# Token-mixing block with gated heads, then sixteen routed experts

A Trainium2 kernel in raw Bass, and a series of changes to it. Each change is traced through the code, then its result is given.

The kernel streams dense weights through a four-slot ring: ScalarE makes a high part, VectorE the remainder, and TensorE sums three products per pair in PSUM and counts finished chunks in `chunk_used`. After the dense phases VectorE normalises `x2` into `h2`, computes router affinities, and picks `CAP` = 64 tokens per expert through the `f_chain` sequence. ScalarE, Pool and VectorE split `h2` into two bf16 parts and a rest, which TensorE gathers with one-hot matrices. Sixteen expert turns follow, each with 24 weight loads through a six-slot ring, and Pool adds the scattered results to `x2`. SBUF buffers sit at fixed offsets and share bytes between phases, so semaphore waits must keep one phase's data apart from the next.

## The inputs

The reference program's inputs, by name, type and shape:

~~~text
x: float32 [1, 512, 2048]
norm1_g: float32 [1, 2048]
w_in: float32 [1, 2048, 9232]
b_if: float32 [1, 4, 4]
mh_g: float32 [1, 1024]
w_a: float32 [1, 1024, 2048]
w_b: float32 [1, 1024, 2048]
w_out: float32 [1, 2048, 2048]
norm2_g: float32 [1, 2048]
w_router: float32 [1, 2048, 16]
w1: float32 [1, 16, 2048, 1024]
w3: float32 [1, 16, 2048, 1024]
w2: float32 [1, 16, 1024, 2048]
final_g: float32 [2048]
~~~

## The kernel

This version passes the check below. Parts that the changes do not touch are left out, as marked.

~~~python
from contextlib import ExitStack
import numpy as np
import concourse.bass as bass
from concourse import mybir
ACT = mybir.ActivationFunctionType
ALU = mybir.AluOpType
F32 = mybir.dt.float32
F32R = mybir.dt.float32r
BF16 = mybir.dt.bfloat16
AXX = mybir.AxisListType.X
ds = bass.ds
P = 128
SEQ, D = 512, 2048
NT, KD = SEQ // P, D // P
H, DH = 4, 256
DM = H * DH
KM = DM // P
N_GATE = 4 * H
E, CAP, FE = 16, 64, 1024
KF = FE // P
EPS = 1e-6
NB = 512
COL_Q, COL_K, COL_V, COL_O, COL_U = (DM * i for i in range(5))
COL_IF = 5 * DM
COL_GA = COL_IF + N_GATE
COL_GB = COL_GA + D
MASKED = -1e30
DENSE_RING, DENSE_AHEAD = 4, 3
C_ID, C_IOTA, C_PAIR, C_SELI, C_SELF, C_MASK, C_SELROW = 0, 128, 256, 320, 384, 448, 1472
C_END = C_SELROW + 8 * P
def shape_constants():
# ... lines 32 to 43 left out
    c[:, C_MASK:C_MASK + NB] = np.tile(later, (1, NT))
    c[:, C_MASK + NB:C_MASK + 2 * NB] = np.tile(later.T, (1, NT))
# ... lines 46 to 50 left out
def build(nc, x, norm1_g, w_in, b_if, mh_g, w_a, w_b, w_out, norm2_g, w_router, w1, w3, w2, final_g,
# ... lines 52 to 54 left out
    KB = 1024
    BASE = 16512
    def sb(name, kb, shape, dt=F32):
        return nc.alloc_sbuf_tensor_at(name, shape, dt, offset=BASE + int(kb * KB))
    def sem(name):
        return ctx.enter_context(nc.semaphore(name))
# ... lines 61 to 92 left out
    r_g16 = sb("r_g16", 140.5, [N_GATE, NB])
    r_ones = sb("r_ones", 142.5, [64, NB])
    r_1 = sb("r_1", 144.5, [64, NB])
    r_2 = sb("r_2", 146.5, [64, NB])
    r_b = sb("r_b", 148.5, [64, NB])
    r_m = sb("r_m", 150.5, [64, NB])
    r_a = sb("r_a", 152.5, [64, NB])
    hm = sb("hm", 188, [P, KM, NB])
    merged = sb("merged", 108, [P, KD, NB])
    bh = sb("bh", 140, [P, KM, NB], F32R)
    bl = sb("bl", 156, [P, KM, NB], F32R)
    sig = sb("sig", 172, [P, 4, NB])
    x2 = sb("x2", 140, [P, NT, D])
    x2t = sb("x2t", 108, [P, KD, NB])
    gain = sb("gain", 76, [P, D])
    h2 = sb("h2", 12, [P, NT, D])
    logit = sb("logit", 5.75, [P, NT, E])
    work = sb("work", 88, [E, NB])
    picked = sb("picked", 90, [E, NB])
    place = sb("place", 86, [E, NB])
    e_ones = sb("e_ones", 3.75, [E, NB])
    top8 = sb("top8", 84, [E, 8])
    h2_parts = sb("h2_parts", 108, [P, NT, 2, D], BF16)
    h2_rest = sb("h2_rest", 92, [P, NT, D], BF16)
    aff = sb("aff", 204, [P, NT, E + 1])
    slot = sb("slot", 204.5, [P, NT, E + 1])
    gate = sb("gate", 205, [P, 1])
    stat = sb("stat", 205.25, [P, 48])
    ring_at = (172, 180, 188, 196, 28, 36)
    eraw = [sb(f"eraw{s}", kb, [P, D]) for s, kb in enumerate(ring_at)]
    elo = [sb(f"elo{s}", kb, [P, D], F32R) for s, kb in enumerate(ring_at)]
    ehi = sb("ehi", 44, [P, 3, D], F32R)
    act_s = sb("act_s", 68, [P, NB])
    onehot = sb("onehot", 70, [P, NT, P])
    onehot_b = sb("onehot_b", 72, [P, NT, CAP], BF16)
    h_f = sb("h_f", 73, [P, NB])
    xg = sb("xg", 76, [P, KD, P], F32R)
    ab = sb("ab", 84, [P, FE])
    hx = sb("hx", 88, [P, KF, P], F32R)
    onehot_t = sb("onehot_t", 1.75, [P, NB], F32R)
    scattered = sb("scattered", 5.75, [P, 2, NB])
    yh = sb("yh", 12, [P, D], F32R)
    yl = sb("yl", 20, [P, D], F32R)
    fgain = sb("fgain", 44, [P, D])
    junk_g = sb("junk_g", 60, [P, D])
    ps = ctx.enter_context(nc.psum_tensor("ps", [P, 8, NB], F32))
    ident = cst[:, C_ID:C_ID + P]
    iota = cst[:, C_IOTA:C_IOTA + P]
    pair_sum = cst[:, C_PAIR:C_PAIR + CAP]
    g1_col = small[:, 0:16]
    g2_col = small[:, 64:80]
    ss2_parts = small[:, 80:96]
    mh_col = small[:, 16:24]
# ... lines 146 to 155 left out
    def row_chunk(w, k, col, g):
        width = (w.shape[1] - col) // NB * NB
        block = w[k * P:(k + 2) * P, col:col + width].rearrange("(k p) (g n) -> p g k n", p=P, n=NB)
        return block[:, ds(g, 1)].rearrange("p g k n -> p (g k) n")
    A_N, C_N, D_N, E_N = 12, 32, 12, 16
    A_IT, C_IT, D_IT, E_IT = 2, 2, 4, 2
# ... lines 162 to 166 left out
    DENSE = E0 + E_N * E_IT
# ... lines 168 to 222 left out
    E_CH = 24
    RING, E_HI = len(eraw), 3
    @block.sync
    def _(sp):
        def load(n0, per, i, j, src, slots=1):
            n = n0 + j
            if n >= 4 and slots:
                sp.wait_ge(chunk_used, i * per + (n - 4 + slots))
            sp.dma_start(raw[:, n % 4], src).then_inc(raw_in[n % 4], 16)
        sp.dma_start(cst[:, 0:C_MASK], consts[:, 0:C_MASK]).then_inc(ident_in, 16)
        sp.wait_ge(x_in[1], 16)
        for j in range(4):
            load(A0, 0, 0, j, row_chunk(w_in, 2 * j, COL_U, 0))
        sp.dma_start(cst[:, C_MASK:C_END], consts[:, C_MASK:C_END]).then_inc(tables_in, 16)
        for i in range(A_IT):
            for j in range(4 if i == 0 else 0, 8):
# ... lines 239 to 260 left out
        def load_expert(n, c, used=True):
            if used:
                sp.wait_ge(echunk_used, n * E_CH + (c - RING + 1))
            if c < 16:
                w = w1 if c < 8 else w3
                k = 2 * (c % 8)
                src = w[ds(n, 1), k * P:(k + 2) * P, :].rearrange("e (k p) n -> p (e k) n", p=P)
                dst = eraw[c % RING].rearrange("p (k n) -> p k n", k=2)
            else:
                k = c - 16
                src = w2[ds(n, 1), k * P:(k + 1) * P, :].rearrange("e p n -> p (e n)")
                dst = eraw[c % RING][:]
            sp.dma_start(dst, src).then_inc(eraw_in[c % RING], 16)
        for c in range(E_CH):
            if c == 0:
                sp.wait_ge(merged_ready, 2 * D_IT)
            if c == 4:
                sp.wait_ge(rest_p_ready, 2)
            load_expert(0, c, used=c >= RING)
        with sp.Fori(2, E + 1) as turn:
            for c in range(E_CH):
                load_expert(turn - 1, c)
        for t in range(NT):
            sp.wait_ge(fin_ready, t + 1)
            sp.dma_start(out[t * P:(t + 1) * P, :], x2[:, t]).then_inc(out_written, 16)
        sp.wait_ge(out_written, 16 * NT)
    @block.scalar
    def _(act):
        copy = ACT.Copy
        def split_hi(n0, per, i, j):
            n = n0 + j
            act.wait_ge(raw_in[n % DENSE_RING], i * (per // DENSE_RING * 16) + 16 * (n // DENSE_RING + 1))
            if n >= DENSE_RING:
                act.wait_ge(chunk_used, i * per + (n - DENSE_RING + 1))
            act.activation(hi[:, n % DENSE_RING], raw[:, n % DENSE_RING], copy).then_inc(hi_ready, 1)
        for t in range(NT):
            act.dma_start(xin[:, t], x[t * P:(t + 1) * P, :]).then_inc(x_in[t], 16)
# ... lines 298 to 309 left out
        for k in range(KD):
            act.wait_ge(xt_mm, k + 1)
            act.activation(xh[:, k], ps[:, k % 8], copy, scale=g1_col[:, k:k + 1]).then_inc(xh_ready, 1)
            if k >= KD - DENSE_AHEAD - 1 and k < KD - 1:
                split_hi(A0, 0, 0, k - (KD - DENSE_AHEAD - 1))
        act.wait_ge(dft_in, 16)
        act.wait_ge(ss1_ready, NT)
        act.activation(dft_hi[:], dft_raw[:], copy).then_inc(dft_hi_ready, 1)
        act.activation(wif_h[:], wif[:], copy).then_inc(wif_hi_ready, 1)
        for i in range(A_IT):
            for j in range(A_N):
# ... lines 321 to 331 left out
                if i == 1 and j == 6:
                    act.wait_ge(rows_t, 1)
                    act.activation(a_col[:], ps[:, 7, 0:256].rearrange("p (t c) -> p t c", t=NT),
                                   copy).then_inc(cols_ready, 1)
                    act.activation(em_col[:], ps[:, 7, 256:512].rearrange("p (t c) -> p t c", t=NT), ACT.Exp,
                                   scale=-1.0).then_inc(cols_ready, 1)
                if j == 7:
                    act.wait_ge(chunk_used, A0 + i * A_N + 8)
                    for m in range(4):
                        act.activation(uh[:, m], ps[:, m], copy).then_inc(uh_ready, 1)
                    for b in range(8):
                        act.wait_ge(v_mm, 8 * i + b + 1)
                        act.activation(vh[:, b % 4, b // 4], ps[:, (4 + b) % 8], copy).then_inc(vh_ready, 1)
                if j == 11:
                    act.wait_ge(chunk_used, A0 + (i + 1) * A_N)
                    for m in range(2):
                        act.activation(uf[:, 4 * i + m], ps[:, 4 + m], copy).then_inc(uf_act, 1)
        def decay_weights(i, hh, ss):
            act.wait_ge(diag_ready, i * 4 + (2 * hh + 2))
# ... lines 351 to 363 left out
        def head_squares(i, hh, ts):
            for t in ts:
                act.wait_ge(pv_out, i * 8 + (4 * hh + t + 1))
                if t or hh:
                    act.wait_ge(ssh_ready, i * 8 + (4 * hh + t))
                act.activation(junk_h[:], hcomb[:, t], ACT.Square, scale=DH ** -0.5,
                               accum_out=ssh[:, t:t + 1]).then_inc(ssh_ready, 1)
        with act.Fori(0, C_IT) as i:
            for j in range(C_N):
                split_hi(C0, C_N, i, j + DENSE_AHEAD)
                if j == 7:
                    act.wait_ge(chunk_used, i * C_N + (C0 + 8))
                    for m in range(2):
                        act.activation(k_t[:, m], ps[:, 4 + m], copy).then_inc(kq_act, 1)
                if j == 15:
                    act.wait_ge(chunk_used, i * C_N + (C0 + 16))
                    for m in range(2):
                        act.activation(q_t[:, m], ps[:, m], copy).then_inc(kq_act, 1)
                if j in (17, 18):
                    decay_weights(i, 0, (0, 1) if j == 17 else (2, 3))
                if j == 23:
                    act.wait_ge(chunk_used, i * C_N + (C0 + 24))
                    for t in range(2):
                        act.activation(v_aug[:, t, :, 0:DH], ps[:, 4 + t].rearrange("p (h d) -> p h d", h=2),
                                       copy).then_inc(v_act, 1)
                if j in (24, 25):
                    head_squares(i, 0, (0, 1) if j == 24 else (2, 3))
# ... lines 391 to 394 left out
                if j == 31:
                    act.wait_ge(chunk_used, i * C_N + (C0 + 32))
                    for m in range(4):
                        act.activation(o_t[:, m], ps[:, 4 + m], ACT.Tanh, scale=0.5).then_inc(o_tanh, 1)
        for half, base in ((0, D0), (1, D2)):
            src = hm if half else uf
            if half:
                act.wait_ge(chunk_used, D2)
            else:
                act.wait_ge(mh_scaled, 1)
# ... lines 405 to 411 left out
            def gated_group(i, merge_from=None):
                for j in range(D_N):
                    split_hi(base, D_N, i, j + DENSE_AHEAD)
                    if j == 7:
                        act.wait_ge(chunk_used, i * D_N + (base + 8))
                        if half or not isinstance(i, int):
                            act.wait_ge(merged_ready, i + D_IT * half)
                        for m in range(4):
                            act.activation(sig[:, m], ps[:, m], ACT.Tanh, scale=0.5).then_inc(sig_tanh, 1)
                    if j >= 8 and merge_from is not None:
                        for k in range(3 * (j - 8), 3 * (j - 7)):
                            act.activation(xh[:, k], merged[:, k], copy).then_inc(mh_ready, 1)
            if half == 0:
                gated_group(0)
# ... lines 426 to 432 left out
        for k in range(12, KD):
            act.activation(xh[:, k], merged[:, k], copy).then_inc(mh_ready, 1)
        act.wait_ge(chunk_used, E0)
        for t in range(NT):
            act.dma_start(x2[:, t], x[t * P:(t + 1) * P, :]).then_inc(x2_in, 16)
        act.dma_start(wif[:], w_router.rearrange("(k p) n -> p k n", p=P)).then_inc(wr_in, 16)
        def squares(g):
            act.wait_ge(x2_ready, 4 * g + 4)
            for t in range(NT):
                n = 4 * g + t
                if n:
                    act.wait_ge(sq2_ready, n)
                act.activation(junk_f[:], x2[:, t, g * NB:(g + 1) * NB], ACT.Square,
                               accum_out=ss2_parts[:, n:n + 1]).then_inc(sq2_ready, 1)
        def transposed_act(g):
            for c in range(2):
                act.wait_ge(x2t_mm, 4 * g + c + 1)
                act.activation(x2t[:, 4 * g + c], ps[:, 4 * (g % 2) + c], copy).then_inc(x2t_act, 1)
        for g in range(4):
            for j in range(8):
                if 8 * g + j < 4 * 8 - DENSE_AHEAD:
                    split_hi(E0, 0, 0, 8 * g + j + DENSE_AHEAD)
                if g and j == 1:
                    squares(g - 1)
                if g and j == 3:
                    transposed_act(g - 1)
        act.wait_ge(chunk_used, DENSE)
        act.dma_start(gain[:], norm2_g[0:1, :].partition_broadcast(P)).then_inc(gain_in, 16)
        squares(3)
        transposed_act(3)
        for t in range(2):
            act.wait_ge(h2_ready, t + 1)
            if t == 0:
                act.wait_ge(logit_mm, 4)
            act.activation(h2_parts[:, t, 0], h2[:, t], copy).then_inc(part1_ready, 1)
        for t in range(NT):
            act.wait_ge(negmax_ready, 1)
            act.activation(logit[:, t], logit[:, t], ACT.Exp, bias=stat[:, 8 + t:9 + t],
                           accum_out=stat[:, 12 + t:13 + t]).then_inc(expl_ready, 1)
        for t in range(2, NT):
            act.wait_ge(h2_ready, t + 1)
            act.activation(h2_parts[:, t, 0], h2[:, t], copy).then_inc(part1_ready, 1)
        for t in range(NT):
            act.wait_ge(rem1_ready, t + 1)
            act.activation(h2_parts[:, t, 1], h2[:, t], copy).then_inc(part2_ready, 1)
        def split_ehi(n, c, first=False):
            act.wait_ge(eraw_in[c % RING], n * (E_CH // RING * 16) + 16 * (c // RING + 1))
            if not first:
                act.wait_ge(echunk_used, n * E_CH + (c - E_HI + 1))
            act.activation(ehi[:, c % E_HI], eraw[c % RING][:], copy).then_inc(ehi_ready, 1)
        def gathered_hi(n, half):
            act.wait_ge(gather_mm, 2 * n + (half + 1))
            act.activation(xg[:, 8 * half:8 * half + 8, 0:CAP], ps[:, half].rearrange("p (k n) -> p k n", k=8),
                           copy).then_inc(xgh_ready, 1)
        def onehot_bf16(n):
            act.wait_ge(onehot_ready, n + 1)
            act.activation(onehot_b[:], onehot[:, :, 0:CAP], copy).then_inc(onehot_b_ready, 1)
        act.wait_ge(logit_mm, 4)
        for c in range(E_HI):
            split_ehi(0, c, True)
        onehot_bf16(0)
        gathered_hi(0, 0)
        gathered_hi(0, 1)
        def expert(n, last):
            for c in range(E_CH):
                if c and not (last and c > E_CH - E_HI):
                    split_ehi(n, c + E_HI - 1)
                if 2 <= c <= 9:
                    for blk in (2 * c - 4, 2 * c - 3):
                        act.wait_ge(sc_out_mm, n * 16 + (blk + 1))
                        act.wait_ge(acc_ready, n * 16 + (blk - 1 + 2))
                        act.activation(scattered[:, blk % 2], ps[:, 4 + blk % 4], copy).then_inc(scat_out, 1)
                if c == 15:
                    act.wait_ge(echunk_used, n * E_CH + 16)
                    for b in range(2):
                        act.activation(ab[:, b * NB:(b + 1) * NB], ps[:, 2 + b], copy).then_inc(b_out, 1)
                    onehot_bf16(n + 1)
                    act.wait_ge(h_ready, n + 1)
                    act.activation(hx[:, :, 0:CAP], h_f[:].rearrange("p (k n) -> p k n", k=KF),
                                   copy).then_inc(hh_ready, 1)
                if c == 7:
                    act.wait_ge(echunk_used, n * E_CH + 8)
                    for b in range(2):
                        act.activation(ab[:, b * NB:(b + 1) * NB], ps[:, b], copy).then_inc(a_out, 1)
                if c == 9:
                    act.wait_ge(at_mm, n + 1)
                    act.activation(act_s[:], ps[:, 0], ACT.Tanh, scale=0.5).then_inc(a_tanh, 1)
                if c == 13:
                    act.wait_ge(onehot_t_mm, n + 1)
                    act.activation(onehot_t[:], ps[:, 1], copy).then_inc(onehot_t_ready, 1)
                if c == 19:
                    gathered_hi(n + 1, 0)
                if c == 22:
                    gathered_hi(n + 1, 1)
                if c == 23:
                    act.wait_ge(echunk_used, n * E_CH + E_CH)
                    act.wait_ge(gate_ready, n + 1)
                    for b in range(4):
                        act.activation(yh[:, b * NB:(b + 1) * NB], ps[:, 4 + b], copy,
                                       scale=gate[:, 0:1]).then_inc(yh_ready, 1)
        with act.Fori(0, E - 1) as n:
            expert(n, False)
# ... lines 535 to 544 left out
    def _(pool):
# ... lines 546 to 553 left out
            pool.tensor_tensor(rs1[:, t:t + 1], rs1[:, t:t + 1], neg_half[:, 0:1], ALU.pow).then_inc(rs1_ready, 1)
        pool.wait_ge(dft_lo_ready, 1)
        pool.wait_ge(ul_ready, 4 * A_IT)
        pool.wait_ge(chunk_used, C0)
        pool.memset(v_aug[:, :, :, DH:DH + 1], 1.0).then_inc(ones_ready, 1)
        with pool.Fori(0, C_IT) as i:
            for hh in range(2):
                pool.wait_ge(ssh_ready, i * 8 + 4 * hh + 4)
                pool.tensor_tensor(rsh, ssh, eps4, ALU.add).then_inc(rsh_mid, 1)
                pool.wait_ge(rsh_mid, i * 2 + (hh + 1))
                pool.tensor_tensor(rsh, rsh, neg_half, ALU.pow).then_inc(rsh_ready, 1)
        pool.wait_ge(ss2_ready, 1)
        pool.tensor_scalar(stat[:, 4:8], stat[:, 0:4], 1.0 / D, EPS, ALU.mult, ALU.add).then_inc(rs2_mid, 1)
        pool.wait_ge(rs2_mid, 1)
        pool.tensor_tensor(stat[:, 4:8], stat[:, 4:8], neg_half, ALU.pow).then_inc(rs2_ready, 1)
        for t in range(NT):
            pool.wait_ge(part1_ready, t + 1)
            pool.tensor_tensor(h2[:, t], h2[:, t], h2_parts[:, t, 0], ALU.subtract).then_inc(rem1_ready, 1)
        for t in range(2, NT):
            pool.wait_ge(part2_ready, t + 1)
            pool.tensor_tensor(h2_rest[:, t], h2[:, t], h2_parts[:, t, 1], ALU.subtract).then_inc(rest_p_ready, 1)
        pool.wait_ge(rest_ready, 2)
        pool.memset(yh[:].bitcast(F32), 0.0).then_inc(yh_ready, 4)
        pool.memset(yl[:].bitcast(F32), 0.0).then_inc(yl_ready, 4)
        pool.wait_ge(aff_t_mm, 1)
        pool.memset(onehot_t[:].bitcast(F32), 0.0).then_inc(onehot_t_ready, 1)
        pool.wait_ge(x2_ready, 16)
        pool.sem_inc(acc_ready, 2)
        with pool.Fori(0, E) as n:
            for blk in range(16):
                t, b = blk // 4, blk % 4
                pool.wait_ge(scat_out, n * 16 + (blk + 1))
                dst = x2[:, t, b * NB:(b + 1) * NB]
                pool.tensor_tensor(dst, dst, scattered[:, blk % 2], ALU.add).then_inc(acc_ready, 1)
        for t in range(NT):
            pool.wait_ge(ss3_ready, t + 1)
            pool.tensor_scalar(stat[:, 4 + t:5 + t], stat[:, t:t + 1], 1.0 / D, EPS, ALU.mult,
                               ALU.add).then_inc(rs3_mid, 1)
            pool.wait_ge(rs3_mid, t + 1)
            pool.tensor_tensor(stat[:, 4 + t:5 + t], stat[:, 4 + t:5 + t], neg_half[:, 0:1],
                               ALU.pow).then_inc(rs3_ready, 1)
    @block.vector
    def _(dve):
        def split_lo(n0, per, i, j):
            n = n0 + j
            dve.wait_ge(hi_ready, i * per + (n + 1))
            at = n % DENSE_RING
            dve.tensor_tensor(lo[:, at], raw[:, at], hi[:, at].bitcast(F32),
                              ALU.subtract).then_inc(lo_ready, 1)
# ... lines 603 to 637 left out
        for i in range(A_IT):
            for j in range(A_N):
# ... lines 640 to 651 left out
                if j == 11:
                    dve.wait_ge(chunk_used, A0 + (i + 1) * A_N)
                    for m in range(2, 4):
                        dve.tensor_copy(uf[:, 4 * i + m], ps[:, 4 + m]).then_inc(uf_dve, 1)
        dve.wait_ge(tables_in, 16)
        def mask_diagonal(i, hh):
            for d in range(2):
                dve.wait_ge(bc_mm, i * 4 + (2 * hh + d + 1))
                dve.tensor_tensor(diag[:, d], ps[:, d], cst[:, C_MASK + d * NB:C_MASK + (d + 1) * NB],
                                  ALU.add).then_inc(diag_ready, 1)
# ... lines 662 to 696 left out
        def head_norm(i, hh):
            dve.wait_ge(rsh_ready, i * 2 + (hh + 1))
            for t in range(NT):
                dve.tensor_scalar(hcomb[:, t], hcomb[:, t], rsh[:, t:t + 1], None, ALU.mult).then_inc(hn_ready, 1)
            dve.wait_ge(hn_t, i * 2 + (hh + 1))
            for c in range(2):
                dve.tensor_copy(hm[:, ds(i * 4 + (2 * hh + c), 1)].rearrange("p a b -> p (a b)"),
                                ps[:, c]).then_inc(hm_out, 1)
        with dve.Fori(0, C_IT) as i:
            for j in range(C_N):
                split_lo(C0, C_N, i, j + DENSE_AHEAD)
                if j == 7:
                    dve.wait_ge(chunk_used, i * C_N + (C0 + 8))
                    for m in range(2, 4):
                        dve.tensor_copy(k_t[:, m], ps[:, 4 + m]).then_inc(kq_dve, 1)
                    dve.tensor_copy(sel_pair[:].rearrange("p a b -> p (a b)"),
                                    cst[0:64, ds(i * 4 * P + C_SELROW, 4 * P)]).then_inc(sel_ready, 1)
                if j == 15:
                    dve.wait_ge(chunk_used, i * C_N + (C0 + 16))
                    for m in range(2, 4):
                        dve.tensor_copy(q_t[:, m], ps[:, m]).then_inc(kq_dve, 1)
# ... lines 718 to 720 left out
                if j == 23:
                    dve.wait_ge(chunk_used, i * C_N + (C0 + 24))
                    for t in range(2, 4):
                        dve.tensor_copy(v_aug[:, t, :, 0:DH],
# ... lines 725 to 744 left out
        def merged_lo(ks):
            for k in ks:
                dve.wait_ge(mh_ready, k + 1)
                dve.tensor_tensor(xl[:, k], merged[:, k], xh[:, k].bitcast(F32), ALU.subtract).then_inc(ml_ready, 1)
        for half, base in ((0, D0), (1, D2)):
# ... lines 750 to 755 left out
            def merge_group(i, merge_from=None):
                for j in range(D_N):
# ... lines 758 to 760 left out
                    if j == 11:
                        dve.wait_ge(chunk_used, i * D_N + (base + D_N))
                        for m in range(4):
                            dve.wait_ge(sig_tanh, i * 4 + (4 * D_IT * half + m + 1))
# ... lines 765 to 781 left out
        def add_out(g):
            dve.wait_ge(chunk_used, E0 + 8 * (g + 1))
            if g == 0:
                dve.wait_ge(x2_in, 16 * NT)
            for t in range(NT):
                dst = x2[:, t, g * NB:(g + 1) * NB]
                dve.tensor_tensor(dst, dst, ps[:, 4 * (g % 2) + t], ALU.add).then_inc(x2_ready, 1)
        def transposed_dve(g):
            for c in range(2, 4):
                dve.wait_ge(x2t_mm, 4 * g + c + 1)
                dve.tensor_copy(x2t[:, 4 * g + c], ps[:, 4 * (g % 2) + c]).then_inc(x2t_dve, 1)
        def add_logits(g):
            dve.wait_ge(logit_mm, g + 1)
            part = ps[:, 4 * (g % 2), 0:NT * E].rearrange("p (t e) -> p t e", t=NT)
            if g == 0:
                dve.tensor_copy(logit[:], part).then_inc(logit_added, 1)
            else:
                dve.wait_ge(logit_added, g)
                dve.tensor_tensor(logit[:], logit[:], part, ALU.add).then_inc(logit_added, 1)
# ... lines 801 to 819 left out
                          ALU.add).then_inc(ss2_ready, 1)
        transposed_dve(3)
        def normed(t):
            dve.scalar_tensor_tensor(h2[:, t], x2[:, t], stat[:, 4 + t:5 + t], gain[:], ALU.mult,
                                     ALU.mult).then_inc(h2_ready, 1)
        dve.wait_ge(rs2_ready, 1)
        dve.wait_ge(gain_in, 16)
        normed(0)
        normed(1)
        add_logits(3)
        dve.wait_ge(logit_added, 4)
        dve.tensor_tensor(logit[:], logit[:], stat[:, 4:8].unsqueeze(2).to_broadcast([P, NT, E]),
                          ALU.mult).then_inc(logit_scaled, 1)
        dve.wait_ge(logit_scaled, 1)
        dve.tensor_reduce(stat[:, 8:12], logit[:], AXX, ALU.max, negate=True).then_inc(negmax_ready, 1)
        normed(2)
        dve.wait_ge(expl_ready, NT)
        dve.reciprocal(stat[:, 16:20], stat[:, 12:16]).then_inc(f_chain, 1)
        dve.wait_ge(f_chain, 4)
        for t in range(NT):
            dve.tensor_scalar(aff[:, t, 0:E], logit[:, t], stat[:, 16 + t:17 + t], None,
                              ALU.mult).then_inc(aff_ready, 1)
        dve.wait_ge(aff_t_mm, 1)
        dve.tensor_copy(work[:], ps[0:E, 5]).then_inc(f_chain, 1)
        normed(3)
        n = 5
        for r in range(CAP // 8):
            dve.wait_ge(f_chain, n)
            dve.max(top8[:], work[:]).then_inc(f_chain, 1)
            dve.wait_ge(f_chain, n + 1)
            dve.match_replace(work[:], top8[:], work[:], -1.0).then_inc(f_chain, 1)
            n += 2
        dve.wait_ge(f_chain, n)
        dve.tensor_scalar(picked[:], work[:], 0.0, None, ALU.is_lt).then_inc(f_chain, 1)
        dve.wait_ge(f_chain, n + 1)
        dve.tensor_tensor_scan(place[:], e_ones[:], picked[:], 0.0, ALU.mult, ALU.add).then_inc(f_chain, 1)
        dve.wait_ge(f_chain, n + 2)
        dve.tensor_tensor(place[:], place[:], picked[:], ALU.mult).then_inc(f_chain, 1)
        dve.wait_ge(f_chain, n + 3)
        dve.tensor_scalar(place[:], place[:], 1.0, None, ALU.subtract).then_inc(f_chain, 1)
        def rest(t):
            dve.wait_ge(part2_ready, t + 1)
            dve.tensor_tensor(h2_rest[:, t], h2[:, t], h2_parts[:, t, 1], ALU.subtract).then_inc(rest_ready, 1)
        rest(0)
        dve.wait_ge(slot_mm, 1)
        dve.tensor_copy(slot[:, :, 0:E], ps[:, 6, 0:NT * E].rearrange("p (t e) -> p t e", t=NT)).then_inc(slot_ready, 1)
        def split_elo(n, c):
            dve.wait_ge(ehi_ready, n * E_CH + (c + 1))
            dve.tensor_tensor(elo[c % RING][:], eraw[c % RING][:], ehi[:, c % E_HI].bitcast(F32),
                              ALU.subtract).then_inc(elo_ready, 1)
        def gathered_lo(n, half):
            dve.wait_ge(xgh_ready, 2 * n + (half + 1))
            dve.tensor_tensor(xg[:, 8 * half:8 * half + 8, CAP:2 * CAP],
                              ps[:, half].rearrange("p (k n) -> p k n", k=8),
                              xg[:, 8 * half:8 * half + 8, 0:CAP].bitcast(F32),
                              ALU.subtract).then_inc(xgl_ready, 1)
        def build_onehot(n):
            dve.tensor_tensor(onehot[:], cst[:, C_IOTA:C_IOTA + P].unsqueeze(1).to_broadcast([P, NT, P]),
                              slot[:, :, ds(n, 1)].to_broadcast([P, NT, P]), ALU.is_equal).then_inc(onehot_ready, 1)
        def gate_out(n):
            dve.wait_ge(gate_g_mm, n + 1)
            dve.tensor_copy(gate[:], ps[:, 2, 0:1]).then_inc(gate_ready, 1)
        dve.wait_ge(slot_ready, 1)
        build_onehot(0)
        rest(1)
        for c in range(E_HI):
            split_elo(0, c)
        gathered_lo(0, 0)
        gathered_lo(0, 1)
        gate_out(0)
        def expert(n, last):
            for c in range(E_CH):
                if c and not (last and c > E_CH - E_HI):
                    split_elo(n, c + E_HI - 1)
                if c == 10:
                    dve.wait_ge(a_tanh, n + 1)
                    dve.scalar_tensor_tensor(act_s[:], act_s[:], 1.0, ps[:, 0], ALU.add,
                                             ALU.mult).then_inc(silu_ready, 1)
                if c == 14:
                    dve.wait_ge(onehot_t_mm, n + 1)
                    build_onehot(n + 1)
                if c == 15:
                    dve.wait_ge(bt_mm, n + 1)
                    dve.wait_ge(silu_ready, n + 1)
                    dve.scalar_tensor_tensor(h_f[:], ps[:, 2], 0.5, act_s[:], ALU.mult,
                                             ALU.mult).then_inc(h_ready, 1)
                    dve.wait_ge(hh_ready, n + 1)
                    dve.tensor_tensor(hx[:, :, CAP:2 * CAP], h_f[:].rearrange("p (k n) -> p k n", k=KF),
                                      hx[:, :, 0:CAP].bitcast(F32), ALU.subtract).then_inc(hl_ready, 1)
                if c == 19:
                    gathered_lo(n + 1, 0)
                if c == 22:
                    gathered_lo(n + 1, 1)
                if c == 23:
                    for b in range(4):
                        dve.wait_ge(yh_ready, n * 4 + (b + 5))
                        dve.scalar_tensor_tensor(yl[:, b * NB:(b + 1) * NB], ps[:, 4 + b], gate[:, 0:1],
                                                 yh[:, b * NB:(b + 1) * NB].bitcast(F32), ALU.mult,
                                                 ALU.subtract).then_inc(yl_ready, 1)
                    dve.wait_ge(yl_ready, n * 4 + 8)
                    gate_out(n + 1)
        with dve.Fori(0, E - 1) as n:
# ... lines 922 to 924 left out
        def final_norm(t):
            dve.wait_ge(fg_in, 16)
            dve.wait_ge(rs3_ready, t + 1)
            dve.scalar_tensor_tensor(x2[:, t], x2[:, t], stat[:, 4 + t:5 + t], fgain[:], ALU.mult,
                                     ALU.mult).then_inc(fin_ready, 1)
# ... lines 930 to 940 left out
    def _(pe):
        def three(dst, wh, wl, mh, ml, first, last):
            pe.matmul(dst, wh, mh, start=first, stop=False)
            pe.matmul(dst, wh, ml, start=False, stop=False)
            return pe.matmul(dst, wl, mh, start=False, stop=last)
        def weights_stationary(n0, per, i, j, mh, ml, bank0, k0, k_total, done=None):
            n = n0 + j
            pe.wait_ge(lo_ready, i * per + (n + 1))
            for kk in range(2):
                k = k0 + kk
                for m in range(4):
                    cols = slice(m * P, (m + 1) * P)
                    ins = three(ps[:, bank0 + m], hi[:, n % DENSE_RING, kk, cols], lo[:, n % DENSE_RING, kk, cols],
                                mh[:, k], ml[:, k], k == 0, k == k_total - 1)
            ins.then_inc(chunk_used, 1)
        def tokens_stationary(n0, per, i, j, bank0, k0, k_total):
            n = n0 + j
            pe.wait_ge(lo_ready, i * per + (n + 1))
            for kk in range(2):
                k = k0 + kk
                for t in range(NT):
                    tok = slice(t * P, (t + 1) * P)
                    ins = three(ps[:, bank0 + t], xh[:, k, tok], xl[:, k, tok], hi[:, n % DENSE_RING, kk], lo[:, n % DENSE_RING, kk],
                                k == 0, k == k_total - 1)
            ins.then_inc(chunk_used, 1)
        pe.wait_ge(ident_in, 16)
        for t in range(NT):
# ... lines 968 to 978 left out
        for i in range(A_IT):
# ... lines 980 to 1020 left out
            for t in range(NT):
                n = base + 8 + t
                pe.wait_ge(lo_ready, n + 1)
                for m in range(4):
                    for cs in range(2):
                        c0 = cs * DH + (m % 2) * P
                        ins = three(ps[:, 4 + m], vh[:, t, m // 2, c0:c0 + P], vl[:, t, m // 2, c0:c0 + P],
                                    hi[:, n % DENSE_RING, cs], lo[:, n % DENSE_RING, cs], t == 0 and cs == 0, t == NT - 1 and cs == 1)
                ins.then_inc(chunk_used, 1)
        def decay_rows(i, hh):
            for d in range(2):
                pe.matmul(ps[:, d], sel_pair[:, 2 * hh + d], neg_m[:], start=True, stop=True).then_inc(bc_mm, 1)
        def scores(i, hh, ss):
            for s in ss:
                if s >= 2:
                    pe.wait_ge(p_ready, i * 16 + (8 * hh + 2 * s - 2))
                elif hh:
                    pe.wait_ge(pv_out, i * 8 + 4)
                for c in range(2):
                    ins = pe.matmul(ps[:, 2 + s % 2], k_t[:, 2 * hh + c, s * P:(s + 1) * P],
                                    q_t[:, 2 * hh + c], start=c == 0, stop=c == 1)
                ins.then_inc(sc_mm, 1)
# ... lines 1043 to 1055 left out
        def head_transpose(i, hh):
            pe.wait_ge(hn_ready, i * 8 + (4 * hh + 4))
            for t in range(NT):
                for c in range(2):
                    ins = pe.transpose(ps[:, c, t * P:(t + 1) * P], hcomb[:, t, c * P:(c + 1) * P], ident)
            ins.then_inc(hn_t, 1)
# ... lines 1062 to 1101 left out
            def gated_group(i, first):
                for j in range(8):
                    weights_stationary(base, D_N, i, j, xh, xl, 0, 2 * j, KD)
                pe.wait_ge(bl_ready, KM * (half + 1))
                if not first:
                    pe.wait_ge(merged_ready, i + D_IT * half)
                for j in range(4):
                    weights_stationary(base, D_N, i, 8 + j, bh, bl, 4, 2 * j, KM)
                pe.wait_ge(sig_tanh, i * 4 + (4 * D_IT * half + 4))
# ... lines 1111 to 1114 left out
        def transpose_x2(g):
            pe.wait_ge(x2_ready, 4 * g + 4)
            for c in range(4):
                for t in range(NT):
                    at = (4 * g + c) * P
                    ins = pe.transpose(ps[:, 4 * (g % 2) + c, t * P:(t + 1) * P], x2[:, t, at:at + P], ident)
                ins.then_inc(x2t_mm, 1)
        def logits(g):
            pe.wait_ge(x2t_act, 2 * g + 2)
            pe.wait_ge(x2t_dve, 2 * g + 2)
            if g == 0:
                pe.wait_ge(wg_ready, 1)
            for t in range(NT):
                for c in range(4):
                    k = 4 * g + c
                    ins = pe.matmul(ps[:, 4 * (g % 2), t * E:(t + 1) * E], x2t[:, k, t * P:(t + 1) * P], wif[:, k],
                                    start=c == 0, stop=c == 3)
            ins.then_inc(logit_mm, 1)
        for g in range(4):
            if g == 1:
# ... lines 1135 to 1148 left out
        for t in range(NT):
            ins = pe.transpose(ps[0:E, 5, t * P:(t + 1) * P], aff[:, t, 0:E], ident)
        ins.then_inc(aff_t_mm, 1)
        pe.wait_ge(f_chain, 5 + 2 * (CAP // 8) + 4)
        for t in range(NT):
            ins = pe.transpose(ps[:, 6, t * E:(t + 1) * E], place[:, t * P:(t + 1) * P], ident[0:E, 0:E])
        ins.then_inc(slot_mm, 1)
        def gather(ks, done):
            for k in ks:
                dst, cols = ps[:, k // 8, (k % 8) * CAP:(k % 8 + 1) * CAP], slice(k * P, (k + 1) * P)
                for t in range(NT):
                    pe.matmul(dst, h2_parts[:, t, 0, cols], onehot_b[:, t], start=t == 0, stop=False)
                    pe.matmul(dst, h2_parts[:, t, 1, cols], onehot_b[:, t], start=False, stop=False)
                    ins = pe.matmul(dst, h2_rest[:, t, cols], onehot_b[:, t], start=False, stop=t == NT - 1)
            if done:
                ins.then_inc(gather_mm, 1)
        def gather_gate(g):
            for t in range(NT):
                ins = pe.matmul(ps[:, 2, 0:1], onehot[:, t], aff[:, t, ds(g, 1)], start=t == 0, stop=t == NT - 1)
            ins.then_inc(gate_g_mm, 1)
        def scatter(blk):
            t, b = blk // 4, blk % 4
            tok, cols = slice(t * P, (t + 1) * P), slice(b * NB, (b + 1) * NB)
            pe.matmul(ps[:, 4 + b], onehot_t[:, tok], yh[:, cols], start=True, stop=False)
            pe.matmul(ps[:, 4 + b], onehot_t[:, tok], yl[:, cols], start=False, stop=True).then_inc(sc_out_mm, 1)
        pe.wait_ge(onehot_b_ready, 1)
        pe.wait_ge(rest_ready, 2)
        pe.wait_ge(rest_p_ready, 2)
        gather(range(0, 8), True)
        gather(range(8, 16), True)
        gather_gate(0)
        with pe.Fori(0, E) as n:
            pe.wait_ge(xgl_ready, n * 2 + 2)
            for c in range(E_CH):
# ... lines 1183 to 1204 left out
                if 1 <= c <= 8:
                    if c == 1:
                        pe.wait_ge(yl_ready, n * 4 + 4)
                        pe.wait_ge(onehot_t_ready, n + 1)
                    for blk in (2 * c - 2, 2 * c - 1):
                        if blk >= 4:
# ... lines 1211 to 1235 left out
                if c == 22:
                    gather_gate(n + 1)
        pe.wait_ge(yl_ready, 4 * E + 4)
        pe.wait_ge(onehot_t_ready, E + 1)
        for blk in range(16):
            pe.wait_ge(acc_ready, 16 * E + 2 + max(blk - 3, 0))
            scatter(blk)
_INS = ["x", "norm1_g", "w_in", "b_if", "mh_g", "w_a", "w_b", "w_out", "norm2_g", "w_router", "w1", "w3", "w2",
        "final_g"]
def kernel(**inputs):
    import concourse.bacc as bacc
    from concourse.bass_utils import run_bass_kernel_spmd
    nc = bacc.Bacc("TRN2", target_bir_lowering=False, num_devices=1)
    arrays = {f"in_{n}": np.ascontiguousarray(inputs[n]) for n in _INS}
    arrays["in_consts"], arrays["in_dft_channel"], arrays["in_dft_token"] = shape_constants()
    views = {n: nc.dram_tensor(n, a.shape, mybir.dt.from_np(a.dtype), kind="ExternalInput").ap()
             for n, a in arrays.items()}
    out = nc.dram_tensor("out", (1, SEQ, D), F32, kind="ExternalOutput").ap()
    make(nc, views, out)
    return run_bass_kernel_spmd(nc, [arrays], core_ids=[0]).results[0]["out"]
def make(nc, v, out):
    build(nc, v["in_x"].rearrange("b s d -> (b s) d"), v["in_norm1_g"],
          v["in_w_in"].rearrange("l d n -> (l d) n"), v["in_b_if"], v["in_mh_g"],
          v["in_w_a"].rearrange("l d n -> (l d) n"), v["in_w_b"].rearrange("l d n -> (l d) n"),
          v["in_w_out"].rearrange("l d n -> (l d) n"), v["in_norm2_g"],
          v["in_w_router"].rearrange("l d n -> (l d) n"),
          v["in_w1"].rearrange("l e d n -> (l e) d n"), v["in_w3"].rearrange("l e d n -> (l e) d n"),
          v["in_w2"].rearrange("l e d n -> (l e) d n"), v["in_final_g"], v["in_consts"], v["in_dft_channel"],
          v["in_dft_token"], out.rearrange("b s d -> (b s) d"))
~~~

## The check

Each version is built for the chip and then run in the instruction-level simulator with its race detector on. The run must end, and the outputs must be finite and agree with the reference within bounds. A version can fail by a data race (a PSUM bank conflict among them), a semaphore race, a deadlock, NaN or inf, wrong values, a read of memory that it has not written, or a refusal by the build. The simulator fills memory that was never written with NaN and refuses most reads of bytes that still belong to an earlier tile.

## Change 1, to the kernel above

~~~diff
--- before.py
+++ after.py
@@ -105,7 +105,7 @@
     x2 = sb("x2", 140, [P, NT, D])
     x2t = sb("x2t", 108, [P, KD, NB])
     gain = sb("gain", 76, [P, D])
-    h2 = sb("h2", 12, [P, NT, D])
+    h2 = sb("h2", 44, [P, NT, D])
     logit = sb("logit", 5.75, [P, NT, E])
     work = sb("work", 88, [E, NB])
     picked = sb("picked", 90, [E, NB])
@@ -275,7 +275,7 @@
             if c == 0:
                 sp.wait_ge(merged_ready, 2 * D_IT)
             if c == 4:
-                sp.wait_ge(rest_p_ready, 2)
+                sp.wait_ge(chunk_used, DENSE)
             load_expert(0, c, used=c >= RING)
         with sp.Fori(2, E + 1) as turn:
             for c in range(E_CH):
@@ -460,16 +460,12 @@
         act.dma_start(gain[:], norm2_g[0:1, :].partition_broadcast(P)).then_inc(gain_in, 16)
         squares(3)
         transposed_act(3)
-        for t in range(2):
-            act.wait_ge(h2_ready, t + 1)
-            if t == 0:
-                act.wait_ge(logit_mm, 4)
-            act.activation(h2_parts[:, t, 0], h2[:, t], copy).then_inc(part1_ready, 1)
         for t in range(NT):
             act.wait_ge(negmax_ready, 1)
             act.activation(logit[:, t], logit[:, t], ACT.Exp, bias=stat[:, 8 + t:9 + t],
                            accum_out=stat[:, 12 + t:13 + t]).then_inc(expl_ready, 1)
-        for t in range(2, NT):
+        act.wait_ge(logit_mm, 4)
+        for t in range(NT):
             act.wait_ge(h2_ready, t + 1)
             act.activation(h2_parts[:, t, 0], h2[:, t], copy).then_inc(part1_ready, 1)
         for t in range(NT):
@@ -487,7 +483,8 @@
         def onehot_bf16(n):
             act.wait_ge(onehot_ready, n + 1)
             act.activation(onehot_b[:], onehot[:, :, 0:CAP], copy).then_inc(onehot_b_ready, 1)
-        act.wait_ge(logit_mm, 4)
+        act.wait_ge(rest_ready, 2)
+        act.wait_ge(rest_p_ready, 2)
         for c in range(E_HI):
             split_ehi(0, c, True)
         onehot_bf16(0)
@@ -566,17 +563,16 @@
         pool.tensor_scalar(stat[:, 4:8], stat[:, 0:4], 1.0 / D, EPS, ALU.mult, ALU.add).then_inc(rs2_mid, 1)
         pool.wait_ge(rs2_mid, 1)
         pool.tensor_tensor(stat[:, 4:8], stat[:, 4:8], neg_half, ALU.pow).then_inc(rs2_ready, 1)
+        pool.wait_ge(chunk_used, DENSE)
+        pool.memset(yh[:].bitcast(F32), 0.0).then_inc(yh_ready, 4)
+        pool.memset(yl[:].bitcast(F32), 0.0).then_inc(yl_ready, 4)
+        pool.memset(onehot_t[:].bitcast(F32), 0.0).then_inc(onehot_t_ready, 1)
         for t in range(NT):
             pool.wait_ge(part1_ready, t + 1)
             pool.tensor_tensor(h2[:, t], h2[:, t], h2_parts[:, t, 0], ALU.subtract).then_inc(rem1_ready, 1)
         for t in range(2, NT):
             pool.wait_ge(part2_ready, t + 1)
             pool.tensor_tensor(h2_rest[:, t], h2[:, t], h2_parts[:, t, 1], ALU.subtract).then_inc(rest_p_ready, 1)
-        pool.wait_ge(rest_ready, 2)
-        pool.memset(yh[:].bitcast(F32), 0.0).then_inc(yh_ready, 4)
-        pool.memset(yl[:].bitcast(F32), 0.0).then_inc(yl_ready, 4)
-        pool.wait_ge(aff_t_mm, 1)
-        pool.memset(onehot_t[:].bitcast(F32), 0.0).then_inc(onehot_t_ready, 1)
         pool.wait_ge(x2_ready, 16)
         pool.sem_inc(acc_ready, 2)
         with pool.Fori(0, E) as n:
@@ -832,13 +828,13 @@
                           ALU.mult).then_inc(logit_scaled, 1)
         dve.wait_ge(logit_scaled, 1)
         dve.tensor_reduce(stat[:, 8:12], logit[:], AXX, ALU.max, negate=True).then_inc(negmax_ready, 1)
-        normed(2)
         dve.wait_ge(expl_ready, NT)
         dve.reciprocal(stat[:, 16:20], stat[:, 12:16]).then_inc(f_chain, 1)
         dve.wait_ge(f_chain, 4)
         for t in range(NT):
             dve.tensor_scalar(aff[:, t, 0:E], logit[:, t], stat[:, 16 + t:17 + t], None,
                               ALU.mult).then_inc(aff_ready, 1)
+        normed(2)
         dve.wait_ge(aff_t_mm, 1)
         dve.tensor_copy(work[:], ps[0:E, 5]).then_inc(f_chain, 1)
         normed(3)
~~~

The change moves `h2` to offset 44, starts the `c == 4` expert load at `chunk_used` `DENSE`, advances the Pool memsets, defers `normed(2)` and the first `h2_parts` copies, and makes ScalarE await `rest_ready` and `rest_p_ready` before `split_ehi`. Two things are to be checked: whether `build_onehot(0)` writes `onehot` only after the last use of the `h2` bytes beneath it, and whether `ehi` is written only after `h2` is finished with.

`h2` now spans 44 to 76 KiB, 8 KiB per `t`, so `h2[:, 3]` lies at 68 to 76. `onehot` stays at 70 to 72, which is columns 512 to 1023 of that row. VectorE reaches `build_onehot(0)` after `rest(0)`, which waits for `part2_ready` 1, and after `slot_ready`, which rests on `slot_mm` and `f_chain` 25. Row 3 still has work: Pool subtracts `h2_parts[:, 3, 0]` from it, ScalarE copies it for `part2_ready` 4, and Pool reads it for `h2_rest[:, 3]`. VectorE awaits none of these. The one-hot rows overwrite live columns, and a later read of `h2[:, 3]` meets bytes that belong to `onehot`.

`ehi` covers 44 to 68 KiB, rows 0 to 2. Before `split_ehi(0, c, True)` ScalarE waits for `rest_ready` 2, raised by `rest(0)` and `rest(1)`, and for `rest_p_ready` 2, raised by Pool's `h2_rest` for indices 2 and 3. Those are the final readers of the four rows, so `ehi` is safe. VectorE writes `onehot` without any such wait.

Verdict: it reads memory that it has not written, or goes out of bounds.

Result: the version read memory that it had not written, or went out of bounds.

~~~text
RuntimeError: Attempt to read data for sbuf tensor h2_96 (id: 53) accessed memory that's potentially conflicting with
  - onehot_123 (line 58, 
~~~

## Change 2, to the kernel above

~~~diff
--- before.py
+++ after.py
@@ -105,7 +105,7 @@
     x2 = sb("x2", 140, [P, NT, D])
     x2t = sb("x2t", 108, [P, KD, NB])
     gain = sb("gain", 76, [P, D])
-    h2 = sb("h2", 12, [P, NT, D])
+    h2 = sb("h2", 44, [P, NT, D])
     logit = sb("logit", 5.75, [P, NT, E])
     work = sb("work", 88, [E, NB])
     picked = sb("picked", 90, [E, NB])
@@ -122,12 +122,12 @@
     eraw = [sb(f"eraw{s}", kb, [P, D]) for s, kb in enumerate(ring_at)]
     elo = [sb(f"elo{s}", kb, [P, D], F32R) for s, kb in enumerate(ring_at)]
     ehi = sb("ehi", 44, [P, 3, D], F32R)
-    act_s = sb("act_s", 68, [P, NB])
-    onehot = sb("onehot", 70, [P, NT, P])
-    onehot_b = sb("onehot_b", 72, [P, NT, CAP], BF16)
-    h_f = sb("h_f", 73, [P, NB])
+    act_s = sb("act_s", 74, [P, NB])
+    onehot = sb("onehot", 84, [P, NT, P])
+    onehot_b = sb("onehot_b", 86, [P, NT, CAP], BF16)
+    h_f = sb("h_f", 72, [P, NB])
     xg = sb("xg", 76, [P, KD, P], F32R)
-    ab = sb("ab", 84, [P, FE])
+    ab = sb("ab", 68, [P, FE])
     hx = sb("hx", 88, [P, KF, P], F32R)
     onehot_t = sb("onehot_t", 1.75, [P, NB], F32R)
     scattered = sb("scattered", 5.75, [P, 2, NB])
@@ -469,7 +469,8 @@
             act.wait_ge(negmax_ready, 1)
             act.activation(logit[:, t], logit[:, t], ACT.Exp, bias=stat[:, 8 + t:9 + t],
                            accum_out=stat[:, 12 + t:13 + t]).then_inc(expl_ready, 1)
-        for t in range(2, NT):
+        act.wait_ge(logit_mm, 4)
+        for t in range(NT):
             act.wait_ge(h2_ready, t + 1)
             act.activation(h2_parts[:, t, 0], h2[:, t], copy).then_inc(part1_ready, 1)
         for t in range(NT):
@@ -487,7 +488,8 @@
         def onehot_bf16(n):
             act.wait_ge(onehot_ready, n + 1)
             act.activation(onehot_b[:], onehot[:, :, 0:CAP], copy).then_inc(onehot_b_ready, 1)
-        act.wait_ge(logit_mm, 4)
+        act.wait_ge(rest_ready, 2)
+        act.wait_ge(rest_p_ready, 2)
         for c in range(E_HI):
             split_ehi(0, c, True)
         onehot_bf16(0)
@@ -566,17 +568,16 @@
         pool.tensor_scalar(stat[:, 4:8], stat[:, 0:4], 1.0 / D, EPS, ALU.mult, ALU.add).then_inc(rs2_mid, 1)
         pool.wait_ge(rs2_mid, 1)
         pool.tensor_tensor(stat[:, 4:8], stat[:, 4:8], neg_half, ALU.pow).then_inc(rs2_ready, 1)
+        pool.wait_ge(chunk_used, DENSE)
+        pool.memset(yh[:].bitcast(F32), 0.0).then_inc(yh_ready, 4)
+        pool.memset(yl[:].bitcast(F32), 0.0).then_inc(yl_ready, 4)
+        pool.memset(onehot_t[:].bitcast(F32), 0.0).then_inc(onehot_t_ready, 1)
         for t in range(NT):
             pool.wait_ge(part1_ready, t + 1)
             pool.tensor_tensor(h2[:, t], h2[:, t], h2_parts[:, t, 0], ALU.subtract).then_inc(rem1_ready, 1)
         for t in range(2, NT):
             pool.wait_ge(part2_ready, t + 1)
             pool.tensor_tensor(h2_rest[:, t], h2[:, t], h2_parts[:, t, 1], ALU.subtract).then_inc(rest_p_ready, 1)
-        pool.wait_ge(rest_ready, 2)
-        pool.memset(yh[:].bitcast(F32), 0.0).then_inc(yh_ready, 4)
-        pool.memset(yl[:].bitcast(F32), 0.0).then_inc(yl_ready, 4)
-        pool.wait_ge(aff_t_mm, 1)
-        pool.memset(onehot_t[:].bitcast(F32), 0.0).then_inc(onehot_t_ready, 1)
         pool.wait_ge(x2_ready, 16)
         pool.sem_inc(acc_ready, 2)
         with pool.Fori(0, E) as n:
@@ -832,13 +833,13 @@
                           ALU.mult).then_inc(logit_scaled, 1)
         dve.wait_ge(logit_scaled, 1)
         dve.tensor_reduce(stat[:, 8:12], logit[:], AXX, ALU.max, negate=True).then_inc(negmax_ready, 1)
-        normed(2)
         dve.wait_ge(expl_ready, NT)
         dve.reciprocal(stat[:, 16:20], stat[:, 12:16]).then_inc(f_chain, 1)
         dve.wait_ge(f_chain, 4)
         for t in range(NT):
             dve.tensor_scalar(aff[:, t, 0:E], logit[:, t], stat[:, 16 + t:17 + t], None,
                               ALU.mult).then_inc(aff_ready, 1)
+        normed(2)
         dve.wait_ge(aff_t_mm, 1)
         dve.tensor_copy(work[:], ps[0:E, 5]).then_inc(f_chain, 1)
         normed(3)
@@ -860,7 +861,6 @@
         def rest(t):
             dve.wait_ge(part2_ready, t + 1)
             dve.tensor_tensor(h2_rest[:, t], h2[:, t], h2_parts[:, t, 1], ALU.subtract).then_inc(rest_ready, 1)
-        rest(0)
         dve.wait_ge(slot_mm, 1)
         dve.tensor_copy(slot[:, :, 0:E], ps[:, 6, 0:NT * E].rearrange("p (t e) -> p t e", t=NT)).then_inc(slot_ready, 1)
         def split_elo(n, c):
@@ -881,6 +881,7 @@
             dve.tensor_copy(gate[:], ps[:, 2, 0:1]).then_inc(gate_ready, 1)
         dve.wait_ge(slot_ready, 1)
         build_onehot(0)
+        rest(0)
         rest(1)
         for c in range(E_HI):
             split_elo(0, c)
~~~

The change moves `h2` to offset 44, relocates `act_s`, `onehot`, `onehot_b`, `h_f` and `ab`, advances the Pool memsets, widens the second part-one copy loop to `range(NT)`, and reorders `normed(2)` and `rest(0)`. Two things are to be checked: whether `onehot` and `onehot_b` are written only after `top8` and `place` are dead, and whether each `h2_parts[:, t, 0]` finally holds the rounding of the unreduced `h2[:, t]`.

`onehot` now takes 84 to 86 KiB and `onehot_b` 86 to 86.5, over `top8` at 84 and `place` at 86. The final subtraction into `place` brings `f_chain` to 25. TensorE waits for that count, transposes `place` and raises `slot_mm`. VectorE waits for it, copies `slot`, and runs `build_onehot(0)` after `slot_ready`; `onehot_bf16(0)` waits for `onehot_ready`. Both older buffers are dead by then.

`for t in range(2):` still stands before the exponentials, and the later loop is now `for t in range(NT):`, so ScalarE writes `h2_parts[:, 0, 0]` twice. The second copy waits for `logit_mm` 4 and `h2_ready` 1, both met before the first began, and `negmax_ready` rests on nothing that awaits `part1_ready`. No wait separates the two writes: they race. Pool's subtraction, released at `part1_ready` 1, can also reduce `h2[:, 0]` before the second copy rounds it.

`part1_ready` gets six increments, so Pool's wait for 3 passes on the second copy of row 0. That fault needs this copy finished, so the double write is met first.

Verdict: it fails with a data race.

Result: the version failed with a data race.

~~~text
RaceCondition: Single-core race (core 0)
WRITE(h2_parts_103) without proper synchronization with prior op WRITE(h2_parts_103) which is Activation instruction #469, but this WRITE is only synchronized with Activation instructions through #468.
Prior Instruction I-2027 : ACT Activation wait:S[logit_mm]>=4 out=[dt.bfloat16@h2_parts_103_set:[[16384, 128], [1, 2048]]] in=[dt.float32@h2_96_set:[[8192, 128], [1, 2048]], 0, 1, 0] func=ActivationFunctionType.Copy  update:S[part1_ready]++1
Current Instruction I-2040 : ACT Activation wait:S[h2_ready]>=1 out=[dt.bfloat16@h2_parts_103_set:[[16384, 128], [1, 2048]]] in=[dt.float32@h2_96_set:[[8192, 128], [1, 2048]], 0, 1, 0] func=ActivationFunctionType.Copy  update:S[part1_ready]++1
~~~

## Change 3, to the kernel above

~~~diff
--- before.py
+++ after.py
@@ -105,7 +105,7 @@
     x2 = sb("x2", 140, [P, NT, D])
     x2t = sb("x2t", 108, [P, KD, NB])
     gain = sb("gain", 76, [P, D])
-    h2 = sb("h2", 12, [P, NT, D])
+    h2 = sb("h2", 44, [P, NT, D])
     logit = sb("logit", 5.75, [P, NT, E])
     work = sb("work", 88, [E, NB])
     picked = sb("picked", 90, [E, NB])
@@ -122,12 +122,12 @@
     eraw = [sb(f"eraw{s}", kb, [P, D]) for s, kb in enumerate(ring_at)]
     elo = [sb(f"elo{s}", kb, [P, D], F32R) for s, kb in enumerate(ring_at)]
     ehi = sb("ehi", 44, [P, 3, D], F32R)
-    act_s = sb("act_s", 68, [P, NB])
-    onehot = sb("onehot", 70, [P, NT, P])
-    onehot_b = sb("onehot_b", 72, [P, NT, CAP], BF16)
-    h_f = sb("h_f", 73, [P, NB])
+    act_s = sb("act_s", 74, [P, NB])
+    onehot = sb("onehot", 84, [P, NT, P])
+    onehot_b = sb("onehot_b", 86, [P, NT, CAP], BF16)
+    h_f = sb("h_f", 72, [P, NB])
     xg = sb("xg", 76, [P, KD, P], F32R)
-    ab = sb("ab", 84, [P, FE])
+    ab = sb("ab", 68, [P, FE])
     hx = sb("hx", 88, [P, KF, P], F32R)
     onehot_t = sb("onehot_t", 1.75, [P, NB], F32R)
     scattered = sb("scattered", 5.75, [P, 2, NB])
@@ -275,7 +275,7 @@
             if c == 0:
                 sp.wait_ge(merged_ready, 2 * D_IT)
             if c == 4:
-                sp.wait_ge(rest_p_ready, 2)
+                sp.wait_ge(chunk_used, DENSE)
             load_expert(0, c, used=c >= RING)
         with sp.Fori(2, E + 1) as turn:
             for c in range(E_CH):
@@ -460,16 +460,12 @@
         act.dma_start(gain[:], norm2_g[0:1, :].partition_broadcast(P)).then_inc(gain_in, 16)
         squares(3)
         transposed_act(3)
-        for t in range(2):
-            act.wait_ge(h2_ready, t + 1)
-            if t == 0:
-                act.wait_ge(logit_mm, 4)
-            act.activation(h2_parts[:, t, 0], h2[:, t], copy).then_inc(part1_ready, 1)
         for t in range(NT):
             act.wait_ge(negmax_ready, 1)
             act.activation(logit[:, t], logit[:, t], ACT.Exp, bias=stat[:, 8 + t:9 + t],
                            accum_out=stat[:, 12 + t:13 + t]).then_inc(expl_ready, 1)
-        for t in range(2, NT):
+        act.wait_ge(logit_mm, 4)
+        for t in range(NT):
             act.wait_ge(h2_ready, t + 1)
             act.activation(h2_parts[:, t, 0], h2[:, t], copy).then_inc(part1_ready, 1)
         for t in range(NT):
@@ -487,7 +483,8 @@
         def onehot_bf16(n):
             act.wait_ge(onehot_ready, n + 1)
             act.activation(onehot_b[:], onehot[:, :, 0:CAP], copy).then_inc(onehot_b_ready, 1)
-        act.wait_ge(logit_mm, 4)
+        act.wait_ge(rest_ready, 2)
+        act.wait_ge(rest_p_ready, 2)
         for c in range(E_HI):
             split_ehi(0, c, True)
         onehot_bf16(0)
@@ -566,17 +563,16 @@
         pool.tensor_scalar(stat[:, 4:8], stat[:, 0:4], 1.0 / D, EPS, ALU.mult, ALU.add).then_inc(rs2_mid, 1)
         pool.wait_ge(rs2_mid, 1)
         pool.tensor_tensor(stat[:, 4:8], stat[:, 4:8], neg_half, ALU.pow).then_inc(rs2_ready, 1)
+        pool.wait_ge(chunk_used, DENSE)
+        pool.memset(yh[:].bitcast(F32), 0.0).then_inc(yh_ready, 4)
+        pool.memset(yl[:].bitcast(F32), 0.0).then_inc(yl_ready, 4)
+        pool.memset(onehot_t[:].bitcast(F32), 0.0).then_inc(onehot_t_ready, 1)
         for t in range(NT):
             pool.wait_ge(part1_ready, t + 1)
             pool.tensor_tensor(h2[:, t], h2[:, t], h2_parts[:, t, 0], ALU.subtract).then_inc(rem1_ready, 1)
         for t in range(2, NT):
             pool.wait_ge(part2_ready, t + 1)
             pool.tensor_tensor(h2_rest[:, t], h2[:, t], h2_parts[:, t, 1], ALU.subtract).then_inc(rest_p_ready, 1)
-        pool.wait_ge(rest_ready, 2)
-        pool.memset(yh[:].bitcast(F32), 0.0).then_inc(yh_ready, 4)
-        pool.memset(yl[:].bitcast(F32), 0.0).then_inc(yl_ready, 4)
-        pool.wait_ge(aff_t_mm, 1)
-        pool.memset(onehot_t[:].bitcast(F32), 0.0).then_inc(onehot_t_ready, 1)
         pool.wait_ge(x2_ready, 16)
         pool.sem_inc(acc_ready, 2)
         with pool.Fori(0, E) as n:
@@ -832,7 +828,6 @@
                           ALU.mult).then_inc(logit_scaled, 1)
         dve.wait_ge(logit_scaled, 1)
         dve.tensor_reduce(stat[:, 8:12], logit[:], AXX, ALU.max, negate=True).then_inc(negmax_ready, 1)
-        normed(2)
         dve.wait_ge(expl_ready, NT)
         dve.reciprocal(stat[:, 16:20], stat[:, 12:16]).then_inc(f_chain, 1)
         dve.wait_ge(f_chain, 4)
@@ -860,7 +855,6 @@
         def rest(t):
             dve.wait_ge(part2_ready, t + 1)
             dve.tensor_tensor(h2_rest[:, t], h2[:, t], h2_parts[:, t, 1], ALU.subtract).then_inc(rest_ready, 1)
-        rest(0)
         dve.wait_ge(slot_mm, 1)
         dve.tensor_copy(slot[:, :, 0:E], ps[:, 6, 0:NT * E].rearrange("p (t e) -> p t e", t=NT)).then_inc(slot_ready, 1)
         def split_elo(n, c):
@@ -881,6 +875,7 @@
             dve.tensor_copy(gate[:], ps[:, 2, 0:1]).then_inc(gate_ready, 1)
         dve.wait_ge(slot_ready, 1)
         build_onehot(0)
+        rest(0)
         rest(1)
         for c in range(E_HI):
             split_elo(0, c)
~~~

The change moves `h2` and five expert buffers, gates the `c == 4` load on `chunk_used`, merges the part-one copies into one loop, advances the Pool memsets, removes `normed(2)` from its place after `negmax_ready`, and moves `rest(0)` after `build_onehot(0)`. Two things are to be checked: whether every `h2[:, t]` is written and `h2_ready` reaches `NT`, and whether `onehot_b` overwrites `place` only after its last read.

`normed(t)` writes `h2[:, t]` and raises `h2_ready` by 1. VectorE still calls `normed(0)`, `normed(1)` and `normed(3)`; the call with 2 is removed and not placed elsewhere, so the count ends at 3. ScalarE's merged loop waits for `t + 1`. At `t` = 2 it waits for 3, which `normed(3)` supplies, and copies `h2[:, 2]`, the 8 KiB from 60 to 68. No `normed` call filled them, and Pool's in-place subtraction of that row comes only after this copy. The copy reads bytes that hold no `h2` data, and the check refuses it.

A second fault lies one step on: `t` = 3 waits for `h2_ready` 4, which is never reached. ScalarE issues the copy of index 2 before that wait, so the bad read is met first.

`onehot_b` at 86 KiB lies over `place`. TensorE transposes `place` after `f_chain` 25 and raises `slot_mm`; VectorE copies `slot`, builds `onehot` after `slot_ready`, and `onehot_bf16(0)` waits for `onehot_ready`. That overwrite is ordered after the last read.

Verdict: it reads memory that it has not written, or goes out of bounds.

Result: the version read memory that it had not written, or went out of bounds.

~~~text
RuntimeError: Attempt to read data for sbuf tensor h2_96 (id: 53) accessed memory that's potentially conflicting with
  - xh_55 (line 58, 
~~~

## Change 4, to the kernel above

~~~diff
--- before.py
+++ after.py
@@ -460,16 +460,12 @@
         act.dma_start(gain[:], norm2_g[0:1, :].partition_broadcast(P)).then_inc(gain_in, 16)
         squares(3)
         transposed_act(3)
-        for t in range(2):
-            act.wait_ge(h2_ready, t + 1)
-            if t == 0:
-                act.wait_ge(logit_mm, 4)
-            act.activation(h2_parts[:, t, 0], h2[:, t], copy).then_inc(part1_ready, 1)
         for t in range(NT):
             act.wait_ge(negmax_ready, 1)
             act.activation(logit[:, t], logit[:, t], ACT.Exp, bias=stat[:, 8 + t:9 + t],
                            accum_out=stat[:, 12 + t:13 + t]).then_inc(expl_ready, 1)
-        for t in range(2, NT):
+        act.wait_ge(logit_mm, 4)
+        for t in range(NT):
             act.wait_ge(h2_ready, t + 1)
             act.activation(h2_parts[:, t, 0], h2[:, t], copy).then_inc(part1_ready, 1)
         for t in range(NT):
@@ -487,10 +483,11 @@
         def onehot_bf16(n):
             act.wait_ge(onehot_ready, n + 1)
             act.activation(onehot_b[:], onehot[:, :, 0:CAP], copy).then_inc(onehot_b_ready, 1)
-        act.wait_ge(logit_mm, 4)
+        onehot_bf16(0)
+        act.wait_ge(rest_ready, 2)
+        act.wait_ge(rest_p_ready, 2)
         for c in range(E_HI):
             split_ehi(0, c, True)
-        onehot_bf16(0)
         gathered_hi(0, 0)
         gathered_hi(0, 1)
         def expert(n, last):
~~~

The change merges ScalarE's part-one copies into one loop after the exponentials, moves `onehot_bf16(0)` ahead of the first `split_ehi` calls, and replaces the second `logit_mm` wait with waits on `rest_ready` and `rest_p_ready`. Two things are to be checked: whether `onehot_ready`, `rest_ready` and `rest_p_ready` can all be reached without anything ScalarE issues later, and whether `h2_parts` is written only after the last read of `x2t`.

`onehot_bf16(0)` waits for `onehot_ready` 1, from VectorE's `build_onehot(0)`. Before that call VectorE waits for `expl_ready` `NT`, `aff_t_mm`, `part2_ready` 1 in `rest(0)`, and `slot_mm`, which TensorE raises after `f_chain` 25. ScalarE issues its four exponentials first, so `normed(3)`, which stands behind `expl_ready`, can bring `h2_ready` to 4, and the merged loop brings `part1_ready` to 4. Pool answers with `rem1_ready` 4, and the part-two loop gives `part2_ready` 4. Then `rest(0)` and `rest(1)` make `rest_ready` 2, and Pool's indices 2 and 3 make `rest_p_ready` 2. Each count that ScalarE contributes stands ahead of the three waits in its own program, so all three are reached.

`h2_parts` and `x2t` both start at 108 KiB and cover 32 KiB. The matmuls of `logits(g)` read `x2t` and raise `logit_mm` once per `g`, four times in all. `act.wait_ge(logit_mm, 4)` stands before the merged loop, and the part-two loop follows it. The first write of `h2_parts` comes after the last read of `x2t`.

Verdict: it passes the check.

Result: the version passed the check.

## Change 5, to the kernel above

~~~diff
--- before.py
+++ after.py
@@ -566,17 +566,16 @@
         pool.tensor_scalar(stat[:, 4:8], stat[:, 0:4], 1.0 / D, EPS, ALU.mult, ALU.add).then_inc(rs2_mid, 1)
         pool.wait_ge(rs2_mid, 1)
         pool.tensor_tensor(stat[:, 4:8], stat[:, 4:8], neg_half, ALU.pow).then_inc(rs2_ready, 1)
+        pool.wait_ge(chunk_used, DENSE)
+        pool.memset(yh[:].bitcast(F32), 0.0).then_inc(yh_ready, 4)
+        pool.memset(yl[:].bitcast(F32), 0.0).then_inc(yl_ready, 4)
+        pool.memset(onehot_t[:].bitcast(F32), 0.0).then_inc(onehot_t_ready, 1)
         for t in range(NT):
             pool.wait_ge(part1_ready, t + 1)
             pool.tensor_tensor(h2[:, t], h2[:, t], h2_parts[:, t, 0], ALU.subtract).then_inc(rem1_ready, 1)
         for t in range(2, NT):
             pool.wait_ge(part2_ready, t + 1)
             pool.tensor_tensor(h2_rest[:, t], h2[:, t], h2_parts[:, t, 1], ALU.subtract).then_inc(rest_p_ready, 1)
-        pool.wait_ge(rest_ready, 2)
-        pool.memset(yh[:].bitcast(F32), 0.0).then_inc(yh_ready, 4)
-        pool.memset(yl[:].bitcast(F32), 0.0).then_inc(yl_ready, 4)
-        pool.wait_ge(aff_t_mm, 1)
-        pool.memset(onehot_t[:].bitcast(F32), 0.0).then_inc(onehot_t_ready, 1)
         pool.wait_ge(x2_ready, 16)
         pool.sem_inc(acc_ready, 2)
         with pool.Fori(0, E) as n:
~~~

The change moves the Pool memsets of `yh`, `yl` and `onehot_t` ahead of the `h2` remainder subtractions, behind a wait on `chunk_used` reaching `DENSE` instead of `rest_ready` and `aff_t_mm`. Two things are to be checked: whether the `onehot_t` bytes hold no constants still to be read at that point, and whether the `yh` and `yl` bytes are free of live `h2` data when they are cleared.

The allocation of `cst` is not printed; if it starts at offset 0, `onehot_t` at 1.75 KiB begins at its column 448, which is `C_MASK`, and its 2 KiB match the first `NB` mask columns. `ident` and `iota`, still used by later transposes and `build_onehot`, end at column 256. The mask is read in `mask_diagonal`, whose `diag_ready` ScalarE awaits in `decay_weights` inside the C loop; the chunks that bring `chunk_used` to `DENSE` are split after that loop. This place holds.

`yh` lies at 12 to 20 KiB and `yl` at 20 to 28. `h2` starts at 12 with 8 KiB per `t`, so these are `h2[:, 0]` and `h2[:, 1]`. Pool raises `rs2_ready`, passes `chunk_used` `DENSE` and clears `yh`. VectorE's `normed(0)` waits for `rs2_ready` 1 and `gain_in` 16; the `gain` load itself waits for the same `DENSE`. Neither count is raised by the memset, and VectorE's wait on `yh_ready` stands far later, in `expert`. Two engines write the same 8 KiB with no order between them, and a late memset zeroes the row. `yl` against `normed(1)` repeats the fault one instruction later on each engine.

Verdict: it fails with a data race.

Result: the version failed with a data race.

~~~text
RaceCondition: Single-core race (core 0)
WRITE(h2_96) without proper synchronization with prior op WRITE(yh_131) which is Pool instruction #27, but this WRITE is only synchronized with Pool instructions through #26.
Prior Instruction I-2531 :  PL Memset out=[dt.float32@yh_131_set:[[2048, 128], [1, 2048]]] mode=Const constant=0  update:S[yh_ready]+=4
Current Instruction I-3723 : DVE TensorScalarPtr wait:S[gain_in]>=16 out=[dt.float32@h2_96_set:[[8192, 128], [1, 2048]]] in=[dt.float32@x2_93_set:[[8192, 128], [1, 2048]], dt.float32@stat_108_set+4:[[48, 128], [1, 1]], dt.float32@gain_95_set:[[2048, 128], [1, 2048]]] op0=AluOpType.mult reverse0=False op1=AluOpType.mult reverse1=False apply_transpose=False is_tensor_scalar_addr=False is_scalar_tensor_tensor=True is_tensor_tensor_scan=False negate_second_output=False  update:S[h2_ready]++1
~~~
